# A change to a kernel

A Trainium2 kernel in Tile. Each change is traced through the code before it is run; then its result is given, and at the end why.

## The inputs

From the reference program:

~~~python
D_MODEL = 1024
BATCH = 1
SEQ = 256
DEPTH = 2
DEC_BATCH = 1
DEC_SEQ = 32
PAST_LEN = 128
CHUNK = 64
N_META = 16
QBLOCK = 128
MLA_HEADS = 4
MLA_Q_LORA = 256
MLA_KV_LORA = 128
MLA_NOPE = 64
MLA_ROPE = 32
MLA_V = 64
ROPE_THETA = 10000.0
SB_HEADS = 4
SB_DH = 64
DIFF_HEADS = 4
DIFF_DQK = 32
DIFF_DV = 64
DSA_HEADS = 4
DSA_DH = 64
IDX_HEADS = 8
IDX_DIM = 32
DSA_TOPK = 256
N_BRANCH = 4
BR_W = 256
D_FF = 4 * D_MODEL
T5_BUCKETS = 32
T5_MAX_DIST = 128
LN_EPS = 1e-5
RMS_EPS = 1e-6
NEG_INF = -1e30
DN_ALPHA = (2 * DEPTH) ** 0.25
DN_BETA = (8 * DEPTH) ** -0.25
IN_SIZES = (MLA_Q_LORA, MLA_KV_LORA, MLA_ROPE,
            SB_HEADS * SB_DH, SB_HEADS * SB_DH, SB_HEADS * SB_DH,
            DIFF_HEADS * 2 * DIFF_DQK, DIFF_HEADS * 2 * DIFF_DQK, DIFF_HEADS * DIFF_DV,
            DSA_HEADS * DSA_DH, DSA_HEADS * DSA_DH, DSA_HEADS * DSA_DH,
            IDX_HEADS * IDX_DIM, IDX_DIM, IDX_HEADS,
            N_BRANCH * D_MODEL)
D_IN = int(sum(IN_SIZES))
~~~

The reference program's inputs, by name, type and shape:

~~~text
x_prompt: float32 [1, 256, 1024]
x_sample: float32 [1, 32, 1024]
cache_mla_kv: float32 [2, 1, 128, 128]
cache_mla_pe: float32 [2, 1, 128, 32]
cache_sb_k: float32 [2, 1, 128, 4, 64]
cache_sb_v: float32 [2, 1, 128, 4, 64]
cache_diff_k: float32 [2, 1, 128, 4, 2, 32]
cache_diff_v: float32 [2, 1, 128, 4, 64]
cache_dsa_k: float32 [2, 1, 128, 4, 64]
cache_dsa_v: float32 [2, 1, 128, 4, 64]
cache_dsa_kidx: float32 [2, 1, 128, 32]
meta: float32 [16, 1024]
ln_in_g: float32 [1024]
ln_in_b: float32 [1024]
w_in: float32 [2, 1024, 7112]
mla_qnorm_g: float32 [2, 256]
mla_w_uq: float32 [2, 256, 384]
mla_kvnorm_g: float32 [2, 128]
mla_w_uk: float32 [2, 128, 4, 64]
mla_w_uv: float32 [2, 128, 4, 64]
diff_lambda: float32 [2, 4, 32]
diff_subln_g: float32 [2, 64]
rel_bias: float32 [32, 8]
w_br: float32 [2, 4, 256, 1024]
w_out: float32 [2, 1024, 1024]
ln1_g: float32 [2, 1024]
ln1_b: float32 [2, 1024]
w_ff1: float32 [2, 1024, 4096]
b_ff1: float32 [2, 4096]
w_ff2: float32 [2, 4096, 1024]
b_ff2: float32 [2, 1024]
ln2_g: float32 [2, 1024]
ln2_b: float32 [2, 1024]
~~~

## The kernel

This version passes the check below. Parts that the changes do not touch are left out, as marked.

~~~python
import math
from contextlib import ExitStack
import numpy as np
import concourse.bass as bass
import concourse.tile as tile
from concourse import mybir
from concourse._compat import with_exitstack
F32 = mybir.dt.float32
F32R = mybir.dt.float32r
BF16 = mybir.dt.bfloat16
AF = mybir.ActivationFunctionType
OP = mybir.AluOpType
AX = mybir.AxisListType
PSUM = bass.MemoryType.PSUM
L = 2
# ... lines 16 to 18 left out
NM, NP, NS, NPAST = 16, 256, 32, 128
TP = NM + NP
T = TP + NS
KW = TP + NPAST + NS
ALPHA = (2 * L) ** 0.25
RMS_EPS, LN_EPS = 1e-6, 1e-5
NEG = -1e30
# ... lines 26 to 28 left out
CG = [(16 + 64 * c, 80 + 64 * c) for c in range(4)]
C_ID, C_DUP64, C_DUP32, C_BLK, C_TRI, C_CS, C_SEL = 0, 128, 256, 384, 512, 640, 944
C_N = C_SEL + 16
P_LN = 16
# ... lines 33 to 39 left out
OUTS = {'y': (D, T), 'ckv': (L, 128, T), 'kpe': (L, 32, T), 'sbk': (L, 256, T), 'sbv': (L, T, 256),
        'dfk': (L, 256, T), 'dfv': (L, T, 256), 'dsk': (L, 256, T), 'dsv': (L, T, 256), 'ki': (L, 32, T)}
@with_exitstack
def trunk(ctx: ExitStack, tc, I, O):
    nc = tc.nc
    PE, ACT, DVE, POOL, SP = nc.tensor, nc.scalar, nc.vector, nc.gpsimd, nc.sync
    ep = lambda *a, **k: ctx.enter_context(tc.tile_pool(*a, **k))
    cst = ep(name="cst", bufs=1)
# ... lines 48 to 51 left out
    ctx.enter_context(tc.manual_schedule(engines={mybir.EngineType.PE}))
    def bank(name):
        return ps.tile([128, 512], F32, name=name, tag="mm", bufs=4)
    def bank2(name):
        return ps.tile([128, 2, 512], F32, name=name, tag="at", bufs=2)
    def tbank(name):
        return ps.tile([128, 512], F32, name=name, tag="mm", bufs=4)
    def a_tile(shape, name, dt=F32):
        return sb.tile(shape, dt, name=name, tag="a", bufs=8)
# ... lines 61 to 64 left out
    def e_tile(shape, name, dt=F32):
        return sb.tile(shape, dt, name=name, tag="e", bufs=7)
    def s_tile(shape, name):
        return sb.tile(shape, F32, name=name, tag="s", bufs=20)
    def behind(inst, first):
        if first is not None:
            tc.add_manual_dep(inst.ins, first.ins.name, mybir.DependencyInfo(
                mybir.DependencyClass.NoSync, mybir.DependencyReason.DATA), reason="issue order")
        return inst
    vec = cst.tile([128, P_LN + L * P_N], F32, name="vec")
    ACT.preload_act_table_set("natural_log_exp_and_others")
    con = cst.tile([128, C_N], F32, name="con")
    rb = g_tile([32, RL + 8], "rb")
    negf = e_tile([128, 512], "negf")
# ... lines 79 to 84 left out
    ones = cst.tile([128, 128], F32, name="ones")
    trir = cst.tile([128, 128], F32R, name="trir")
    DVE.memset(ones, 1.0 / D)
    nones = cst.tile([128, 128], F32R, name="nones")
    DVE.tensor_scalar(nones, ones, -1.0 * D, None, op0=OP.mult)
    negb = cst.tile([128, 512], BF16, name="negb")
    identb = cst.tile([128, 128], BF16, name="identb")
    xh = cst.tile([128, KT, T + 2], F32R, name="xh")
# ... lines 93 to 101 stand in the diff
    bias_m = [cst.tile([128, NM], F32, name=f"bm{b}") for b in range(2)]
# ... lines 103 to 108 stand in the diff
            tab = g_tile([128, 2, RL], "tab")
            p = bank2("tabp")
            for j in range(2):
                for half in range(2):
                    h = 4 * b + 2 * j + half
                    PE.matmul(p[64 * half:64 * half + 64, j, :RL], rb[:, RL + h:RL + h + 1].to_broadcast([32, 64]),
                              rb[:, 0:RL], start=True, stop=True)
            ACT.activation(tab, p[:, :, :RL], AF.Copy)
            base = dscr.offset + b * 2 * 128 * (RP + 1)
            for half in range(2):
                SP.dma_start(bass.AP(tensor=dscr.tensor, offset=base + half * 64 * (RP + 1) + (64 if half == 0 else 0),
# ... lines 120 to 122 left out
            for c in (3, 2, 1, 0):
                q0, w = CG[c]
                SP.dma_start(bias_c[b][c], bass.AP(tensor=dscr.tensor, offset=base + 64 + 271 - q0,
                                                   ap=[[RP, 128], [128 * (RP + 1), 2], [1, w]]))
            for t, w, k in ((bias_s[b], NPAST + NS, 271 - NPAST), (bias_m[b], NM, 271)):
                for j in range(2):
                    SP.dma_start(t[64 * j:64 * j + 64], bass.AP(
# ... lines 130 to 136 left out
    class Step:
        def __init__(self, l, name, i, mm, after=None, now=False, pre=None, mid=None, lo=DVE, hold=False, lag=1, one=None):
            self.l, self.c, self.mm, self.after, self.now, self.pre, self.mid, self.lo, self.hold, self.lag, self.one, self.n = (
                l, BLK[name][0] + i, mm, after, now, pre, mid, lo, hold, 0 if now else lag, one, 0)
    def load(st):
        st.raw = wp.tile([128, 1024], F32, name="raw", tag="raw", bufs=3)
        SP.dma_start(st.raw, I['w'][st.l, st.c])
    def split(st):
        st.hi = wp.tile([128, 1024], F32R, name="whi", tag="whi", bufs=3)
        ACT.activation(st.hi, st.raw, AF.Copy)
        st.lo_t = wp.tile([128, 1024], F32R, name="wlo", tag="wlo", bufs=3)
        st.lo.tensor_tensor(st.lo_t, st.raw, st.hi.bitcast(F32), OP.subtract)
    def mm3(out, st, wcol, mh, ml, start, stop):
        PE.matmul(out, st.hi[:, wcol], mh, start=start, stop=False)
        PE.matmul(out, st.hi[:, wcol], ml, start=False, stop=False)
        PE.matmul(out, st.lo_t[:, wcol], mh, start=False, stop=stop)
    def rsqrt(v, n, out=None):
        y = out if out is not None else e_tile([128, T], "y")[:, :n]
        ACT.activation(y, v, AF.Ln)
        ACT.activation(y, y, AF.Exp, scale=-0.5)
        DVE.scalar_tensor_tensor(v, v, -0.5, y, op0=OP.mult, op1=OP.mult)
        DVE.tensor_tensor(v, v, y, OP.mult)
        rsqrt.last = DVE.scalar_tensor_tensor(y, v, 1.5, y, op0=OP.add, op1=OP.mult)
        return y
    class Norm:
# ... lines 162 to 165 left out
        def rk(self, kt):
            return self.r[kt // 4][:, kt % 4, self.c0:T]
        def part(self, kt, eng, operand=True):
            if operand:
                self.operand_of(kt)
            self.sums(kt, eng, eng)
        def operand_of(self, kt):
            c0, g, r = self.c0, vec[:, self.g + kt:self.g + kt + 1], self.rk(kt)
# ... lines 174 to 180 left out
        def sums(self, kt, e2, e1):
# ... lines 182 to 186 left out
            else:
                sq = e_tile([128, T], "sq")[:, self.c0:]
# ... lines 189 to 191 left out
        def stats(self):
            c0 = self.c0
            p = bank2("st")
            for i in range(2):
                PE.matmul(p[:, i, c0:T], ones, self.s[i][:, c0:], start=True, stop=True)
            self.mu, self.rs = (s[:, c0:] for s in self.s)
            ACT.activation(self.mu, p[:, 0, c0:T], AF.Copy)
            v = e_tile([128, T], "v")[:, c0:]
            DVE.tensor_tensor(v, self.mu, self.mu, OP.mult)
            self.first = DVE.scalar_tensor_tensor(v, p[:, 1, c0:T], LN_EPS, v, op0=OP.add, op1=OP.subtract)
            rsqrt(v, T - c0, out=self.rs)
            self.last = rsqrt.last
        def center(self, kt, eng):
            i = eng.tensor_tensor(self.rk(kt), self.rk(kt), self.mu, OP.subtract)
            if eng is DVE:
                behind(i, self.first if kt < 3 else self.last)
        def scale(self, kt, eng):
            eng.tensor_tensor(self.rk(kt), self.rk(kt), self.rs, OP.mult)
        def gain(self, kt):
            DVE.scalar_tensor_tensor(self.rk(kt), self.rk(kt), vec[:, self.g + kt:self.g + kt + 1], self.rs,
                                     op0=OP.mult, op1=OP.mult)
        def operand(self, kt):
# ... lines 214 to 217 left out
        def fold(self, p, a, scale=1.0, bias=None):
            c0 = self.c0
            gb = s_tile([128, 2], "gb")
            DVE.tensor_scalar(gb[:, 0:1], p[:, T:T + 1], -1.0, None, op0=OP.mult)
            if bias is None:
                DVE.tensor_scalar(gb[:, 1:2], p[:, T + 1:T + 2], scale, None, op0=OP.mult)
            else:
                DVE.tensor_tensor(gb[:, 1:2], p[:, T + 1:T + 2], bias, OP.add)
            u = e_tile([128, T], "u")
            behind(DVE.scalar_tensor_tensor(u[:, a:], self.mu[:, a - c0:], gb[:, 0:1], p[:, a:T],
                                            op0=OP.mult, op1=OP.add), self.last)
            return u, gb[:, 1:2]
    norm = [None]
    def layer(l):
        c0 = 0 if l == 0 else NM
        pv = P_LN + l * P_N
        pcol = lambda k: vec[:, pv + k:pv + k + 1]
        nm = norm[0]
        R = {}
# ... lines 237 to 241 left out
        def feat(name, i, after, width, fold=False, **k):
            box = {}
            def one(st, kt, k):
# ... lines 245 to 247 left out
                PE.matmul(box['p'][:, w], (st.lo_t if k == 2 else st.hi)[:, 128 * kt:128 * kt + 128],
                          (xl if k == 1 else xh)[:, kt, w], start=st.n == 0, stop=st.n == 3 * KT - 1)
                st.n += 1
            def mm(st, half):
                for kt in range(4 * half, 4 * half + 4):
                    for k in range(3):
                        one(st, kt, k)
            k['one'] = one
            return add(name, i, mm, lambda st: after(box['p']), **k)
        def q_after(dst, scale, nrm):
            def after(p):
                if nrm is None:
                    ACT.activation(dst()[:, c0:T], p[:, c0:T], AF.Copy, scale=scale)
                else:
                    u, b = nrm.fold(p, c0, scale)
                    DVE.tensor_tensor(u[:, c0:], u[:, c0:], nrm.rs[:, c0 - nrm.c0:], OP.mult)
                    ACT.activation(dst()[:, c0:T], u[:, c0:], AF.Identity, scale=scale, bias=b)
            return after
        def k_after(t, j, out_name, past):
            def after(p):
                k = t()
                ACT.activation(k[:, j, 0:TP], p[:, 0:TP], AF.Copy)
                DVE.tensor_copy(k[:, j, TP + NPAST:KW], p[:, TP:T])
                o = O[out_name][l].rearrange("(j p) t -> p j t", p=128)
                SP.dma_start(o[:, j, 0:TP], k[:, j, 0:TP])
                SP.dma_start(o[:, j, TP:T], k[:, j, TP + NPAST:KW])
            return after
        def v_steps(blk, key, **kw):
            def after(i):
                def f(p):
                    t = R[key, i] = sb.tile([128, T], F32, name="vf", tag="vf", bufs=2)
                    ACT.activation(t, p[:, 0:T], AF.Copy)
                    done.add((key, i))
                return f
            for i in range(2):
                feat(blk, i, after(i), 'k', **kw)
        def lane_v():
            for key, out_name, past in (('VC', 'dfv', 2), ('VD', 'dsv', 0), ('VB', 'sbv', 1)):
                for i in range(2):
# ... lines 287 to 305 stand in the diff
        hr = lambda h: slice(64 * (h % 2), 64 * (h % 2) + 64)
        def scores(g, qf, kf):
            p = bank2("sc")
            if g in ('s', 'm'):
                q0, k0, w = (TP, TP, NPAST + NS) if g == 's' else (0, 0, NM)
                for h in range(4):
                    PE.matmul(p[32 * h:32 * h + 32, 0, :w], qf(h, slice(q0, q0 + 32)), kf(h, slice(k0, k0 + w)),
                              start=True, stop=True)
                return p[:, 0:1, :w], w
            q0, w = CG[g]
            for j in range(2):
                for half in range(2):
                    h = 2 * j + half
                    PE.matmul(p[64 * half:64 * half + 64, j, :w], qf(h, slice(q0, q0 + 64)), kf(h, slice(0, w)),
                              start=True, stop=True)
            return p[:, :, :w], w
        def softmax(src, n, w):
# ... lines 323 to 325 left out
            e = e_tile([128, 2, w], "e")
            for j in range(n):
                ACT.activation(e[:, j], src[:, j], AF.Exp, bias=mx[:, j:j + 1], accum_out=sm[:, j:j + 1])
            rc = s_tile([128, 2], "rc")
            DVE.reciprocal(rc[:, :n], sm[:, :n])
            for j in range(n):
                DVE.tensor_scalar(e[:, j], e[:, j], rc[:, j:j + 1], None, op0=OP.mult)
            return e
        def put_pt(g, e, w):
            p = tbank("tp")
            def turn(c, j, k0, kn):
                off = 0 if kn > 64 or k0 == 0 else 64
                PE.transpose(p[0:off + kn, c:c + 128], e[:, j, k0 - off:k0 + kn], ident)
                return p[off:off + kn]
# ... lines 340 to 346 stand in the diff
                DVE.tensor_copy(PT0[0:16, :, 0:16], p[0:16, 0:128].rearrange("k (h q) -> k h q", h=4)[:, :, 0:16])
                return
            q0 = CG[g][0]
            tiles = [(PT0, 0, 0, min(w, 128))]
            if w > 128:
                tiles.append((PT1, 80, 128, min(w, 240) - 128))
            if w > 240:
                tiles.append((PT2, 208, 240, 32))
            for t in (tiles[:2], tiles[2:]):
                if t and t[0][0] is PT2:
                    yield
                    p = tbank("tp")
                rows = [[turn(256 * i + 128 * j, j, k0, kn) for j in range(2)][0]
                        for i, (_, _, k0, kn) in enumerate(t)]
                for i, (pt, qoff, k0, kn) in enumerate(t):
                    dst = pt[0:kn, :, q0 - qoff:q0 - qoff + 64]
# ... lines 363 to 374 left out
                        yield from put_pt(*a)
                yield
            for a in q:
                if a:
                    yield from put_pt(*a)
                yield
# ... lines 381 to 389 stand in the diff
            for i in range(n):
                for half in range(2):
                    vv, pp, a, b = tt[half][i]
                    PE.matmul(p[64 * half:64 * half + 64, j, a:b], vv, pp, start=i == 0, stop=True,
                              skip_group_check=True)
        def av(terms):
# ... lines 396 to 399 left out
        def o_put(key, src):
            o = R[key] = o_tile([128, 2, 2, T], key, F32R)
            ACT.activation(o[:, 0, :, c0:], src, AF.Copy)
            DVE.tensor_tensor(o[:, 1, :, c0:], src, o[:, 0, :, c0:].bitcast(F32), OP.subtract)
            done.add(key)
# ... lines 405 to 411 left out
        def rope(p, scale, a, out):
            DVE.scalar_tensor_tensor(out, p[64:96, a:T], scale, CS[64:96, a:], op0=OP.mult, op1=OP.mult)
            t = e_tile([128, T], "t2")[64:96, a:]
            DVE.scalar_tensor_tensor(t, p[96:128, a:T], scale, CS[96:128, a:], op0=OP.mult, op1=OP.mult)
            POOL.tensor_tensor(out, out, t, OP.add)
        def misc_after(p):
            kiT = R['DK'][:, 2]
            for qd in range(4):
# ... lines 420 to 422 left out
                (ACT.activation(dst[:, TP + NPAST:KW], p[0:32, TP:T], AF.Copy) if qd % 2 else
                 DVE.tensor_copy(dst[:, TP + NPAST:KW], p[0:32, TP:T]))
            SP.dma_start(O['ki'][l][:, 0:TP], kiT[0:32, 0:TP])
            SP.dma_start(O['ki'][l][:, TP:T], kiT[0:32, TP + NPAST:KW])
            wiT = R['wiT'] = e_tile([128, T], "wiT")
# ... lines 428 to 431 left out
            SP.dma_start(O['kpe'][l], KPE[64:96])
            done.add('misc')
        def lane_d():
# ... lines 435 to 438 left out
            pw = tbank("pw")
            for c in range(4):
                for par in range(2):
                    PE.matmul(pw[64 * par:64 * par + 64, 4 * c:4 * c + 4], wiT[32:64, CG[c][0]:CG[c][0] + 64],
                              con[32:64, C_SEL + 4 * par:C_SEL + 4 * par + 4], start=True, stop=True)
            for qd in range(4):
                PE.matmul(pw[32 * qd:32 * qd + 32, 16:18], wiT[32:64, TP:T],
# ... lines 446 to 449 left out
            for g, w in [(g, CG[g][1]) for g in range(4)] + [('s', NPAST + NS)]:
# ... lines 451 to 457 left out
            def index(g, part, acc, w):
# ... lines 459 to 465 left out
                else:
                    q0 = CG[g][0]
# ... lines 468 to 533 left out
        def lane_c():
# ... lines 535 to 543 left out
            DVE.tensor_scalar(lam[:, 3:4], pcol(P_SUB), 1.0 - lam_init, None, op0=OP.mult)
# ... lines 545 to 548 left out
            def rows(src, bias, w, out):
                s = e_tile([128, 2, w], "s")
                DVE.tensor_tensor(s, src, bias[:, None, :].to_broadcast([128, 2, w]), OP.add)
# ... lines 552 to 554 left out
                for i in range(2):
                    ACT.activation(s[:, i], s[:, i], AF.Exp, bias=mx[:, i:i + 1], accum_out=sm[:, i:i + 1])
                rc = s_tile([128, 2], "rc2")
                DVE.reciprocal(rc, sm)
                DVE.tensor_tensor(rc[:, 1:2], rc[:, 1:2], lam[:, 2:3], OP.mult)
                DVE.tensor_scalar(s[:, 0], s[:, 0], rc[:, 0:1], None, op0=OP.mult)
                DVE.scalar_tensor_tensor(out, s[:, 1], rc[:, 1:2], s[:, 0], op0=OP.mult, op1=OP.add)
            def front(u):
                g, j = u
                p = bank2("sc")
                if g in ('s', 'm'):
                    q0, k0, w = (TP, TP, NPAST + NS) if g == 's' else (0, 0, NM)
                    for h in range(4):
                        for i in range(2):
                            r = 64 * (h % 2) + 32 * i
                            PE.matmul(p[32 * h:32 * h + 32, i, :w], CQ[r:r + 32, h // 2, q0:q0 + 32],
                                      CK[r:r + 32, h // 2, k0:k0 + w], start=True, stop=True)
                    bias = bias_s[0] if g == 's' else bias_m[0]
                else:
                    q0, w = CG[g]
                    for i in range(2):
                        for half in range(2):
                            r = 64 * half + 32 * i
                            PE.matmul(p[64 * half:64 * half + 64, i, :w], CQ[r:r + 32, j, q0:q0 + 64],
                                      CK[r:r + 32, j, 0:w], start=True, stop=True)
                    bias = bias_c[0][g][:, j]
                if j == 0:
                    cur['e'] = e_tile([128, 2, w], "e")
                rows(p[:, :, :w], bias, w, cur['e'][:, j])
# ... lines 584 to 593 left out
            for j in range(2):
                sq = e_tile([128, T], "sqc")
                ACT.activation(sq[:, c0:], po[:, j, c0:T], AF.Square)
                sqs.append(sq)
            yield
            pr = bank2("rms")
            for j in range(2):
                PE.matmul(pr[:, j, c0:T], blk64, sqs[j][:, c0:], start=True, stop=True)
            for j in range(2):
                v = e_tile([128, T], "v")[:, c0:]
                DVE.tensor_scalar(v, pr[:, j, c0:T], RMS_EPS, None, op0=OP.add)
                rs = rsqrt(v, T - c0)
                DVE.scalar_tensor_tensor(oc[:, j], oc[:, j], lam[:, 3:4], rs, op0=OP.mult, op1=OP.mult)
            yield
            o_put('oC', oc)
# ... lines 609 to 616 stand in the diff
                tt = []
                hi = o_tile([128, 2, 512], "thi", F32R)
# ... lines 619 to 626 stand in the diff
                    t = e_tile([128, 512], "t")
                    ACT.activation(t, z, AF.Abs)
                    ACT.activation(t, t, AF.Exp, scale=-1.0)
                    ACT.activation(t, t, AF.Ln, bias=1.0)
                    DVE.scalar_tensor_tensor(t, z, 0.0, t, op0=OP.max, op1=OP.add)
                    th, tl = hi[:, half], sb.tile([128, 512], F32R, name="tl", tag="tl", bufs=2)
                    ACT.activation(th, t, AF.Copy)
                    DVE.tensor_tensor(tl, t, th.bitcast(F32), OP.subtract)
# ... lines 635 to 638 left out
                a = a_tile([128, 2, 512], "aB")
                for half in range(2):
                    z = pz[:, half]
                    mm = lambda w, o, t: PE.matmul(o, w, t, start=False, stop=True, skip_group_check=True)
                    for t in tt[half]:
                        mm(trir, z, t)
# ... lines 645 to 651 stand in the diff
            yield from need('VB')
            vt = R['VB']
# ... lines 654 to 662 stand in the diff
            t = R['ckr'] = R['lat'][:, 0]
            ACT.activation(t, p[:, 0:T], AF.Copy)
            sq = R['cks'] = R['lat'][:, 1]
            ACT.activation(sq, p[:, 0:T], AF.Square)
            done.add('ackv')
        def cq_after(j):
            def after(p):
# ... lines 670 to 673 left out
                sq = R['cqs'][j] = R['lat'][:, 2 + j]
                ACT.activation(sq[:, c0:], p[:, c0:T], AF.Square)
# ... lines 676 to 678 left out
        def lane_a0():
            yield from need('ackv')
            wt = g_tile([128, 512 + KW], "wt")
            wu, ckv = wt[:, 0:512], wt[:, 512:512 + KW]
            SP.dma_start(wu, I['wu'][l])
            SP.dma_start(ckv[:, TP:TP + NPAST], I['pckv'][l])
            pr = tbank("rms")
            PE.matmul(pr[:, 0:T], ones, R['cks'], start=True, stop=True)
            v = e_tile([128, T], "v")
            DVE.tensor_scalar(v, pr[:, 0:T], 8.0, RMS_EPS, op0=OP.mult, op1=OP.add)
            rs = rsqrt(v, T)
            for (a, b, o0) in ((0, TP, 0), (TP, T, TP + NPAST)):
                DVE.scalar_tensor_tensor(ckv[:, o0:o0 + b - a], R['ckr'][:, a:b], pcol(P_KVN), rs[:, a:b],
                                         op0=OP.mult, op1=OP.mult)
            SP.dma_start(O['ckv'][l][:, 0:TP], ckv[:, 0:TP])
            SP.dma_start(O['ckv'][l][:, TP:T], ckv[:, TP + NPAST:KW])
            yield
            yield from need('acq')
            pr = tbank("rms")
            for j in range(2):
                PE.matmul(pr[:, c0:T], ones, R['cqs'][j][:, c0:], start=j == 0, stop=j == 1)
            v = e_tile([128, T], "v")[:, c0:]
            DVE.tensor_scalar(v, pr[:, c0:T], 4.0, RMS_EPS, op0=OP.mult, op1=OP.add)
            rs = rsqrt(v, T - c0)
            cq = R['cq']
            for j in range(2):
                DVE.scalar_tensor_tensor(cq[:, j, c0:], cq[:, j, c0:], pcol(P_QN + j), rs, op0=OP.mult, op1=OP.mult)
            cqr = R['cqr'] = g_tile([128, 2, 2, T], "cqr", F32R)
            ACT.activation(cqr[:, 0, :, c0:], cq[:, :, c0:], AF.Copy)
            DVE.tensor_tensor(cqr[:, 1, :, c0:], cq[:, :, c0:], cqr[:, 0, :, c0:].bitcast(F32), OP.subtract)
# ... lines 709 to 711 left out
            KA = R['KA'] = [a_tile([96, 2, KW], f"KA{i}") for i in range(2)]
            for h in range(4):
                kk = KA[h // 2][64:96, h % 2]
                POOL.tensor_copy(kk[:, 0:TP], R['KPE'][64:96, 0:TP])
                POOL.tensor_copy(kk[:, TP + NPAST:KW], R['KPE'][64:96, TP:T])
                SP.dma_start(kk[:, TP:TP + NPAST], I['ppe'][l])
            for j in range(2):
                p = tbank("kn")
                for half in range(2):
                    h = 2 * j + half
                    PE.matmul(p[64 * half:64 * half + 64, 0:KW], wu[:, 64 * h:64 * h + 64], ckv, start=True, stop=True)
# ... lines 723 to 739 stand in the diff
            yield from take('A')
            QA, KA, vt = R['QA'], R['KA'], R['VA']
            def front(g):
                src, w = scores(g, lambda h, c: QA[:, h, c], lambda h, c: KA[h // 2][:, h % 2, c])
                return g, softmax(src, src.shape[1], w), w
            yield from pipeline(GROUPS, front)
            po = av(av_pt(vt))
            lock[0] = None
            o_put('oA', po[:, :, c0:T])
        def uq_mm(st, half):
            assert 'cqr' in done, cur_step
            if half == 0:
                R['QA'] = a_tile([96, 4, T], "QA")
            cqr, QA, sc = R['cqr'], R['QA'], 96.0 ** -0.5
            for h in (0, 1) if half == 0 else (2, 3):
# ... lines 755 to 758 left out
                ACT.activation(QA[0:64, h, c0:], p[0:64, c0:T], AF.Copy, scale=sc)
# ... lines 760 to 762 left out
        def d_pre():
            R['DQ'] = a_tile([128, 4, T], "DQ")
            qq = a_tile([128, 4, T], "CBQ")
            R['CQ'], R['BQ'] = qq[:, 0:2], qq[:, 2:4]
        def mark(f, key):
            def after(p):
                f(p)
                done.add(key)
            return after
        qcol = lambda key, j: (lambda: R[key][:, j])
        feat('qi', 0, q_after(qcol('DQ', 2), 1.0, nm), 'q', fold=True, pre=lambda: d_pre(), hold=True,
             lag=1 if l else 2)
        feat('qi', 1, mark(q_after(qcol('DQ', 3), 1.0, nm), 'qi'), 'q', fold=True, mid=(lambda: nm.stats()) if l else None)
        def apply1():
            for kt in range(8):
                nm.center(kt, DVE)
        def apply2():
            for kt in range(8):
                nm.gain(kt)
        feat('dq', 0, q_after(qcol('DQ', 0), 0.125, nm), 'q', fold=True, pre=apply1 if l else None,
             mid=None if l else (lambda: nm.stats()), lo=POOL if l else DVE)
# ... lines 784 to 787 left out
        feat('bq', 0, q_after(qcol('BQ', 0), 0.125, nm), 'q', fold=True, lo=POOL)
        feat('bq', 1, mark(q_after(qcol('BQ', 1), 0.125, nm), 'BQ'), 'q', fold=True)
        def misc_pre():
            for kt in range(8):
                nm.operand(kt)
            if c0:
                POOL.memset(R['BQ'][:, :, 0:c0], 0.0)
            R['DK'] = a_tile([128, 3, KW], "DK")
            SP.dma_start(R['DK'][:, 2, TP:TP + NPAST], I['pki'][l])
            SP.dma_start(R['DK'][:, 0:2, TP:TP + NPAST], I['pk'][l, 0])
# ... lines 798 to 800 left out
        def ck_pre():
            R['CK'] = a_tile([128, 2, KW], "CK")
            SP.dma_start(R['CK'][:, :, TP:TP + NPAST], I['pk'][l, 2])
# ... lines 804 to 808 left out
            R['BK'] = a_tile([128, 2, KW], "BK")
# ... lines 810 to 829 left out
        def br_step(n, i, first=False, last=False):
            def mm(st, half):
                assert ('o' + 'ABCD'[n]) in done and ('g', n, i) in done, (cur_step, done, n)
                if first and i == 0 and half == 0:
                    merged.extend(a_tile([128, 4, T], "mg") for _ in range(2))
                if last and half == 0:
                    R['mh', i], R['ml', i] = (a_tile([128, 4, T], k, F32R) for k in ("mh", "ml"))
                o = R['o' + 'ABCD'[n]]
                for dd in (0, 1) if half == 0 else (2, 3):
                    p = bank("br")
                    for k in range(2):
                        mm3(p[:, c0:T], st, slice(512 * k + 128 * dd, 512 * k + 128 * dd + 128),
                            o[:, 0, k, c0:], o[:, 1, k, c0:], k == 0, k == 1)
                    gg, mg = gates[n, i][:, dd, c0:], merged[i][:, dd, c0:]
                    if first:
                        DVE.tensor_tensor(mg, p[:, c0:T], gg, OP.mult)
                    else:
                        DVE.tensor_tensor(gg, p[:, c0:T], gg, OP.mult)
                        (DVE if last and dd == 3 else POOL).tensor_tensor(mg, mg, gg, OP.add)
                    if last:
                        h, lo = R['mh', i][:, dd, c0:], R['ml', i][:, dd, c0:]
                        ACT.activation(h, mg, AF.Copy)
                        DVE.tensor_tensor(lo, mg, h.bitcast(F32), OP.subtract)
# ... lines 853 to 866 left out
        br_step(3, 0, first=True)
        br_step(3, 1, first=True)
# ... lines 869 to 874 left out
        br_step(0, 0, last=True)
        br_step(1, 1)
        gate_step(0, 7, now=True)
        br_step(0, 1, last=True)
        n1 = {}
        def out_step(d):
            box = {}
            def mm(st, half):
                if half == 0:
                    box['p'] = bank("op")
                if d == 0 and half == 0:
                    R['r'] = [a_tile([128, 4, T], "r") for _ in range(2)]
                    n1['n'] = Norm(R['r'], c0, pv + P_L1G, pv + P_L1B)
                for kt in range(4 * half, 4 * half + 4):
                    mm3(box['p'][:, c0:T], st, slice(128 * kt, 128 * kt + 128), R['mh', kt // 4][:, kt % 4, c0:],
                        R['ml', kt // 4][:, kt % 4, c0:], kt == 0, kt == KT - 1)
            def after(st):
                n = n1['n']
                r = n.rk(d)
                DVE.scalar_tensor_tensor(r, xl[:, d, c0:T].bitcast(F32), ALPHA, box['p'][:, c0:T],
                                         op0=OP.mult, op1=OP.add)
                DVE.scalar_tensor_tensor(r, xh[:, d, c0:T].bitcast(F32), ALPHA, r, op0=OP.mult, op1=OP.add)
                n.part(d, DVE if d == 7 else POOL)
            add('out', d, mm, after, now=d == 7, hold=d == 0)
        for d in range(8):
            out_step(d)
        hh = lambda part, f: R['ht'][f // 4, part][:, f % 4, c0:]
        def ff1_step(f):
            box = {}
            def mm(st, half):
                if half == 0:
                    box['p'] = bank("f1")
                    if f == 0:
                        R['ht'] = {}
                    if f % 4 == 0:
                        al = o_tile if f < 8 else a_tile if f < 20 else g_tile
                        for part in range(2):
                            R['ht'][f // 4, part] = al([128, 4, T], "ht", F32R)
                for kt in range(4 * half, 4 * half + 4):
                    mm3(box['p'][:, c0:T + 2], st, slice(128 * kt, 128 * kt + 128), xh[:, kt, c0:], xl[:, kt, c0:],
                        kt == 0, kt == KT - 1)
            def after(st):
                n = n1['n']
                u, b = n.fold(box['p'], c0, bias=pcol(P_F1B + f))
                u = u[:, c0:]
                POOL.tensor_tensor(u, u, n.rs, OP.mult)
                def rest():
                    ACT.activation(u, u, AF.Relu, bias=b)
                    ACT.activation(u, u, AF.Square)
                    ACT.activation(hh(0, f), u, AF.Copy)
                    DVE.tensor_tensor(hh(1, f), u, hh(0, f).bitcast(F32), OP.subtract)
                later.append(rest)
                if 4 <= f < 20 and f % 2 == 0:
                    d = (f - 4) // 2
                    n.center(d, POOL)
                    n.scale(d, POOL)
                    DVE.tensor_scalar(n.rk(d), n.rk(d), R['ag'][:, 0, d:d + 1], R['ag'][:, 1, d:d + 1],
                                      op0=OP.mult, op1=OP.add)
            def mid():
                if f == 1:
                    n1['n'].stats()
            def pre():
                if f == 3:
                    ag = R['ag'] = sb.tile([128, 2, 8], F32, name="ag", tag="ag", bufs=1)
                    DVE.tensor_scalar(ag[:, 0], vec[:, pv + P_L1G:pv + P_L1G + 8], ALPHA, None, op0=OP.mult)
                    DVE.scalar_tensor_tensor(ag[:, 1], vec[:, pv + P_L1B:pv + P_L1B + 8], ALPHA,
                                             vec[:, pv + P_F2B:pv + P_F2B + 8], op0=OP.mult, op1=OP.add)
            add('ff1', f, mm, after, now=f == 31, pre=pre, mid=mid, hold=f == 0)
        for f in range(32):
            ff1_step(f)
        def ff2_step(d, cidx):
            def mm(st, half):
                if half == 0 and cidx == 0:
                    R['p2'] = bank("f2")
                    if d == 0:
                        last = l + 1 == L
                        n1['m'] = Norm(R['r'], c0, pv + P_L2G, pv + P_L2B)
                        norm[0] = n1['m']
                for i in range(4 * half, 4 * half + 4):
                    f = 8 * cidx + i
                    mm3(R['p2'][:, c0:T], st, slice(128 * i, 128 * i + 128), hh(0, f), hh(1, f), f == 0, f == 31)
                if half == 1 and cidx == 3:
                    R['pp', d] = R['p2']
# ... lines 958 to 964 stand in the diff
                ff2_step(d, cidx)
        lanes = [lane_v(), lane_d(), chain(lane_c(), lane_b(), lane_a()), lane_a0()]
        return lanes
    def chain(*gens):
        for g in gens:
            yield from g
            if TRACE:
                print('  part', g.__name__, cur_step[0])
            yield
    warm = bank("warm")
    for _ in range(20):
        PE.matmul(warm[:, 0:128], nones, nones, start=True, stop=True)
    cur_step = [0]
    r0 = [a_tile([128, 4, T], "x") for _ in range(2)]
# ... lines 979 to 989 left out
    for l in range(L):
# ... lines 991 to 996 left out
    SP.dma_start(vec, I['vec'])
    def load_x(kt):
        SP.dma_start(r0[kt // 4][:, kt % 4], xr[:, kt])
    def load_half(st, h):
# ... lines 1001 to 1003 left out
        SP.dma_start(st.raw[:, c], I['w'][st.l, st.c, :, c])
    def split_half(st, h):
# ... lines 1006 to 1010 left out
        DVE.tensor_tensor(st.lo_t[:, c], st.raw[:, c], st.hi[:, c].bitcast(F32), OP.subtract)
# ... lines 1012 to 1020 left out
    SP.dma_start(rb[:, 0:RL], I['oh'])
    SP.dma_start(rb[:, RL:RL + 8], I['rb'])
    SP.dma_start(con, I['con'])
    SP.dma_start(negf, I['neg'])
    t_of = {}
    for n, a in enumerate(START):
# ... lines 1027 to 1031 left out
    for st in (A, B):
        for kt in range(8):
            for k in range(3):
                order.append((max(t_of[kt], t_of[st, kt // 4]) + (0, 0.3, 0.3)[k], st is B, kt, k, st))
    order.sort(key=lambda o: o[:4])
    def start(st, half):
        if half == 1:
            for _, _, kt, k, s in order:
                s.one(s, kt, k)
    A.mm, B.mm = (lambda st, half: None), start
    for kt in range(8):
# ... lines 1043 to 1045 left out
    for i, st in enumerate(queue):
# ... lines 1047 to 1068 left out
        st.mm(st, 0)
        if prev is not None and prev.hold:
            prev.mm(prev, 1)
# ... lines 1072 to 1074 left out
        if not st.hold:
            st.mm(st, 1)
        active = [g for g in active if g not in dead]
        for f in later:
            f()
        later.clear()
        if st.after:
            pending.append((i + st.lag, st))
        while pending and pending[0][0] <= i:
            s = pending.pop(0)[1]
            s.after(s)
# ... lines 1086 to 1103 stand in the diff
    large = 8 + (np.log(nf / np.float32(8)) / np.float32(math.log(16.0)) * np.float32(8)).astype(np.int32)
    return np.where(rel > 0, 16, 0) + np.where(n < 8, n, np.minimum(large, 15))
def _consts():
    c = np.zeros((128, C_N), np.float32)
    i = np.arange(128)
    c[:, C_ID:C_ID + 128] = np.eye(128)
    c[:, C_DUP64:C_DUP64 + 128] = (i[:, None] % 64 == i[None] % 64)
# ... lines 1111 to 1113 left out
    inv = np.float32(10000.0) ** (-np.arange(16, dtype=np.float32) / np.float32(16))
    pos = np.concatenate([np.arange(TP), NM + NPAST + np.arange(NS)]).astype(np.float32)
    ang = (pos[:, None] * inv[None]).astype(np.float32).T
    c[64:96, C_CS:C_CS + T] = np.concatenate([np.cos(ang)] * 2)
    c[96:128, C_CS:C_CS + T] = np.concatenate([-np.sin(ang), np.sin(ang)])
    for s in range(4):
        for par in range(2):
            c[32 + 2 * s + par, C_SEL + 4 * par + s] = 1.0 / 16
    for s in range(2):
        for qd in range(4):
            c[32 + 4 * s + qd, C_SEL + 8 + 2 * qd + s] = 1.0 / 16
# ... lines 1125 to 1135 stand in the diff
    x = np.concatenate([f['meta'], f['x_prompt'][0], f['x_sample'][0]], 0)
    w_in = f['w_in']
    sizes = dict(cq=256, ckv=128, kpe=32, bq=256, bk=256, bv=256, Cq=256, Ck=256, Cv=256,
                 dq=256, dk=256, dv=256, qi=256, ki=32, wi=8, gate=4096)
    o, off = 0, {}
    for k, n in sizes.items():
        off[k] = w_in[:, :, o:o + n]
        o += n
    W = np.zeros((L, NCH, 128, 1024), np.float32)
    def put(name, i, blk):
        W[:, BLK[name][0] + i] = blk
    def feat(a):
        return a.reshape(L, 8, 128, 128).transpose(0, 2, 1, 3).reshape(L, 128, 1024)
    kpe = off['kpe']
    sw = np.concatenate([kpe[..., 16:], kpe[..., :16]], -1)
    misc = np.concatenate([off['ki'], off['wi'], np.zeros((L, D, 24), np.float32), kpe, sw], -1)
    put('misc', 0, feat(misc))
    for name, src in (('qi', 'qi'), ('dq', 'dq'), ('dk', 'dk'), ('cq', 'Cq'), ('ck', 'Ck'), ('bq', 'bq'),
                      ('bk', 'bk'), ('acq', 'cq'), ('ackv', 'ckv'), ('gate', 'gate'), ('dv', 'dv'), ('cv', 'Cv'),
# ... lines 1155 to 1157 left out
    u = f['mla_w_uq'].reshape(L, 256, 4, 96)
    u = np.concatenate([u, u[..., 80:96], u[..., 64:80]], -1)
    put('uq', 0, u.reshape(L, 2, 128, 512).transpose(0, 2, 1, 3).reshape(L, 128, 1024))
    a = f['w_br'].reshape(L, 4, 2, 128, 2, 512).transpose(0, 1, 4, 3, 2, 5).reshape(L, 8, 128, 1024)
# ... lines 1162 to 1166 left out
    a = f['w_ff2'].reshape(L, 4, 8, 128, 8, 128).transpose(0, 4, 1, 3, 2, 5).reshape(L, 32, 128, 1024)
    for i in range(32):
        put('ff2', i, a[:, i])
    vec = np.zeros((128, P_LN + L * P_N), np.float32)
    col = lambda a: np.asarray(a).reshape(-1, 128).T
    vec[:, 0:8], vec[:, 8:16] = col(f['ln_in_g']), col(f['ln_in_b'])
    for l in range(L):
        b = P_LN + l * P_N
        for o0, a in ((P_QN, f['mla_qnorm_g'][l]), (P_KVN, f['mla_kvnorm_g'][l]),
                      (P_SUB, np.concatenate([f['diff_subln_g'][l]] * 2)), (P_L1G, f['ln1_g'][l]),
# ... lines 1177 to 1179 left out
            vec[:, b + o0:b + o0 + c.shape[1]] = c
    con, neg, oh = _consts()
    pk = np.stack([f[n].reshape(L, NPAST, 256).transpose(0, 2, 1).reshape(L, 2, 128, NPAST).transpose(0, 2, 1, 3)
                   for n in ('cache_dsa_k', 'cache_sb_k', 'cache_diff_k')], 1)
    pv = np.stack([f[n].reshape(L, NPAST, 256) for n in ('cache_dsa_v', 'cache_sb_v', 'cache_diff_v')], 1)
    ki = f['cache_dsa_kidx'][:, 0].transpose(0, 2, 1)
    wu = np.concatenate([f['mla_w_uk'].reshape(L, 128, 256), f['mla_w_uv'].reshape(L, 128, 256)], -1)
    ins = {'x': x.T, 'w': W, 'vec': vec, 'con': con, 'neg': neg, 'lam': f['diff_lambda'], 'oh': oh, 'rb': f['rel_bias'], 'pk': pk, 'pv': pv,
           'pki': np.concatenate([ki] * 4, 1), 'ppe': f['cache_mla_pe'][:, 0].transpose(0, 2, 1),
           'pckv': f['cache_mla_kv'][:, 0].transpose(0, 2, 1), 'wu': wu}
    return {k: np.ascontiguousarray(v, dtype=np.float32) for k, v in ins.items()}
def _unpack(r):
    y = r['y'].T
    tr = lambda n: r[n].transpose(0, 2, 1)
    rows = {'ckv': tr('ckv'), 'kpe': tr('kpe'), 'sbk': tr('sbk'), 'sbv': r['sbv'], 'dfk': tr('dfk'),
            'dfv': r['dfv'], 'dsk': tr('dsk'), 'dsv': r['dsv'], 'ki': tr('ki')}
    shp = {'ckv': (128,), 'kpe': (32,), 'sbk': (4, 64), 'sbv': (4, 64), 'dfk': (4, 2, 32), 'dfv': (4, 64),
           'dsk': (4, 64), 'dsv': (4, 64), 'ki': (32,)}
    out = [y[NM:TP][None], y[TP:][None]]
    for a, b in ((0, TP), (TP, T)):
        for n in ('ckv', 'kpe', 'sbk', 'sbv', 'dfk', 'dfv', 'dsk', 'dsv', 'ki'):
            out.append(rows[n][:, a:b].reshape((L, 1, b - a) + shp[n]))
    return tuple(np.ascontiguousarray(o) for o in out)
# ... lines 1203 to 1207 left out
    I = {k: nc.dram_tensor("in_" + k, v.shape, F32, kind="ExternalInput").ap() for k, v in arrays.items()}
# ... lines 1209 to 1213 left out
~~~

## The check

Each version is built for the chip and then run in the instruction-level simulator with its race detector on. The run must end, and the outputs must be finite and agree with the reference within bounds. A version can fail by a data race, a semaphore race, a deadlock, NaN or inf, wrong values, a read of memory that it has not written, or a refusal by the build. The simulator fills memory that was never written with NaN and refuses most reads of bytes that still belong to an earlier tile. Tile gives a tile its slot at its first write; tiles of one tag take their slots in the order in which the code first writes them, while other ready work may be reordered; a deadlock over slots is found when the kernel is built. The race detector takes semaphore waits and drains, with what follows from them, as order. Queue order serves between TensorE's matmuls and transposes, except in the row-tile case below; on another engine it does not order a compute instruction's write after an earlier compute instruction's read, whatever the distance. It also counts as data races, when nothing orders them, two engines on one PSUM bank and 32-partition quadrant, reads included; two matmuls from different row tiles of one tiling mode into one bank and quadrant; and two Pool instructions in which different Q7 cores both read or both write the same 16 partitions, the cores being counted from each operand's start partition. A wait on an engine's compute instruction covers its earlier compute instructions. Most reads of SBUF or PSUM bytes last written under another tensor's name are refused, padding included.

## Change 1, to the kernel above

~~~diff
--- before.py
+++ after.py
@@ -93,9 +93,8 @@
     xl = cst.tile([128, KT, T + 2], F32R, name="xl")
     PT0 = cst.tile([128, 4, TP], F32, name="PT0")
     PT1 = cst.tile([128, 4, 192], F32, name="PT1")
-    PT2 = cst.tile([32, 4, 64], F32, name="PT2")
+    PT2 = cst.tile([64, 4, 96], F32, name="PT2")
     PTP = cst.tile([128, 4, 32], F32, name="PTP")
-    PTN = cst.tile([32, 4, 32], F32, name="PTN")
     dscr = dr.tile([2, 2, 128, RP + 1], F32, name="dscr")
     bias_c = [[cst.tile([128, 2, w], F32, name=f"bc{b}{c}") for c, (_, w) in enumerate(CG)] for b in range(2)]
     bias_s = [cst.tile([128, NPAST + NS], F32, name=f"bs{b}") for b in range(2)]
@@ -103,6 +102,7 @@
     def setup_lane():
         POOL.memset(PT0, 0.0)
         POOL.memset(PT1, 0.0)
+        POOL.memset(PT2, 0.0)
         yield
         yield
         for b in (1, 0):
@@ -287,19 +287,18 @@
                     yield from need((key, i))
                     t = R[key, i]
                     if i == 0:
-                        vt = R[key] = a_tile([128, 5, 256], key)
+                        vt = R[key] = a_tile([128, 4, 256], key)
                         SP.dma_start(vt[:, 3], I['pv'][l, past])
                     c = slice(128 * i, 128 * i + 128)
                     p = tbank("vp")
                     for ti, t0 in enumerate((0, 128, 176)):
                         PE.transpose(p[:, 128 * ti:128 * ti + 128], t[:, t0:t0 + 128], ident)
                     ACT.activation(vt[:, 0:2, c], p[:, 0:256].rearrange("p (a b) -> p a b", a=2), AF.Copy)
-                    DVE.tensor_copy(vt[0:32, 2, c], p[64:96, 256:384])
-                    DVE.tensor_copy(vt[0:32, 4, c], p[96:128, 256:384])
+                    DVE.tensor_copy(vt[0:64, 2, c], p[64:128, 256:384])
                 o = O[out_name][l]
                 SP.dma_start(o[0:256].rearrange("(a p) c -> p a c", p=128), vt[:, 0:2])
                 SP.dma_start(o[256:272], vt[16:32, 2])
-                SP.dma_start(o[272:304], vt[0:32, 4])
+                SP.dma_start(o[272:304], vt[32:64, 2])
                 done.add(key)
                 yield
         GROUPS = [3, 2, 1, 0, 's'] + (['m'] if l == 0 else [])
@@ -340,7 +339,7 @@
             if g == 's':
                 a, b = turn(0, 0, 0, 128), turn(128, 0, 128, 32)
                 ACT.activation(PTP.rearrange("k h q -> k (h q)"), a[:, 0:128], AF.Copy)
-                DVE.tensor_copy(PTN.rearrange("k h q -> k (h q)"), b[:, 128:256])
+                DVE.tensor_copy(PT2[32:64, :, 64:96], b[:, 128:256].rearrange("k (h q) -> k h q", h=4))
                 return
             if g == 'm':
                 PE.matmul(p[0:16, 0:128], e[:, 0, 0:16], ident, start=True, stop=True)
@@ -381,9 +380,8 @@
         def av_pt(vt):
             return lambda h: [(vt[:, 0, 64 * h:64 * h + 64], PT0[:, h, c0:TP], c0, TP),
                               (vt[:, 1, 64 * h:64 * h + 64], PT1[:, h], 80, TP),
-                              (vt[0:32, 2, 64 * h:64 * h + 64], PT2[:, h], 208, TP),
-                              (vt[:, 3, 64 * h:64 * h + 64], PTP[:, h], TP, T),
-                              (vt[0:32, 4, 64 * h:64 * h + 64], PTN[:, h], TP, T)]
+                              (vt[0:64, 2, 64 * h:64 * h + 64], PT2[:, h], 208, T),
+                              (vt[:, 3, 64 * h:64 * h + 64], PTP[:, h], TP, T)]
         def av_pair(p, j, terms):
             tt = [terms(2 * j), terms(2 * j + 1)]
             n = len(tt[0])
@@ -609,8 +607,8 @@
         def lane_b():
             yield from need('BK', 'BQ')
             BQ, BK = R['BQ'], R['BK']
-            PIECES = ((0, 128, 0, TP, 0), (128, 128, 128, TP, 272), (240, 32, 240, TP, 416),
-                      (TP, 128, TP, T, 448), (TP + NPAST, 32, TP, T, 480))
+            PIECES = ((0, 0, 128, 0, TP, 0), (0, 128, 128, 128, TP, 272), (0, 240, 32, 240, TP, 416),
+                      (32, TP + NPAST, 32, TP, T, 448), (0, TP, 128, TP, T, 480))
             aw = []
             for j in range(2):
                 pz = bank2("z")
@@ -619,8 +617,8 @@
                 for half in range(2):
                     PE.matmul(pz[:, half], identb, negb, start=True, stop=True, skip_group_check=True)
                     r = slice(64 * half, 64 * half + 64)
-                    for k0, kn, qa, qb, o0 in PIECES:
-                        PE.matmul(pz[0:kn, half, o0:o0 + qb - qa], BK[r, j, k0:k0 + kn], BQ[r, j, qa:qb],
+                    for p0, k0, kn, qa, qb, o0 in PIECES:
+                        PE.matmul(pz[p0:p0 + kn, half, o0:o0 + qb - qa], BK[r, j, k0:k0 + kn], BQ[r, j, qa:qb],
                                   start=False, stop=True, skip_group_check=True)
                 for half in range(2):
                     z = pz[:, half]
@@ -645,7 +643,7 @@
                         mm(nones, z[:, 128:272], t[:, 272:416])
                         mm(nones[0:32], z[:, 128:416].rearrange("k (a q) -> k a q", a=2)[:, :, 112:144],
                            t[0:32, None, 416:448].to_broadcast([32, 2, 32]))
-                        mm(nones[0:32], z[:, 448:480], t[0:32, 480:512])
+                        mm(nones[0:64], z[:, 480:512], t[0:64, 448:480])
                 ACT.activation(a, pz, AF.Exp)
                 aw += [a[:, 0], a[:, 1]]
                 yield
@@ -654,9 +652,8 @@
             po = av(lambda h: [
                 (vt[:, 0, 64 * h:64 * h + 64], aw[h][:, c0:272], c0, TP),
                 (vt[:, 1, 64 * h:64 * h + 64], aw[h][:, 272:416], 128, TP),
-                (vt[0:32, 2, 64 * h:64 * h + 64], aw[h][0:32, 416:448], 240, TP),
-                (vt[:, 3, 64 * h:64 * h + 64], aw[h][:, 448:480], TP, T),
-                (vt[0:32, 4, 64 * h:64 * h + 64], aw[h][0:32, 480:512], TP, T)])
+                (vt[0:64, 2, 64 * h:64 * h + 64], aw[h][0:64, 416:480], 240, T),
+                (vt[:, 3, 64 * h:64 * h + 64], aw[h][:, 480:512], TP, T)])
             o_put('oB', po[:, :, c0:T])
         def ckv_after(p):
             R['lat'] = g_tile([128, 4, T], "lat")
@@ -723,17 +720,15 @@
                 ACT.activation(KA[j][0:64, 0], p[0:64, 0:KW], AF.Copy)
                 DVE.tensor_copy(KA[j][0:64, 1], p[64:128, 0:KW])
                 yield
-            vt = R['VA'] = a_tile([128, 5, 256], "VA")
+            vt = R['VA'] = a_tile([128, 4, 256], "VA")
             p = bank2("va")
-            for i, (k0, kn) in enumerate(((0, 128), (128, 128), (240, 32), (TP, 128))):
-                PE.matmul(p[0:kn, i // 2, 256 * (i % 2):256 * (i % 2) + 256], ckv[:, k0:k0 + kn], wu[:, 256:512],
-                          start=True, stop=True)
+            for k0, p0, kn, i in ((0, 0, 128, 0), (128, 0, 128, 1), (240, 0, 32, 2), (TP + NPAST, 32, 32, 2),
+                                  (TP, 0, 128, 3)):
+                PE.matmul(p[p0:p0 + kn, i // 2, 256 * (i % 2):256 * (i % 2) + 256], ckv[:, k0:k0 + kn],
+                          wu[:, 256:512], start=True, stop=True)
             ACT.activation(vt[:, 0:2], p[:, 0].rearrange("p (a b) -> p a b", a=2), AF.Copy)
-            DVE.tensor_copy(vt[0:32, 2], p[0:32, 1, 0:256])
+            DVE.tensor_copy(vt[0:64, 2], p[0:64, 1, 0:256])
             DVE.tensor_copy(vt[:, 3], p[:, 1, 256:512])
-            p = tbank("va")
-            PE.matmul(p[0:32, 0:256], ckv[:, TP + NPAST:KW], wu[:, 256:512], start=True, stop=True)
-            DVE.tensor_copy(vt[0:32, 4], p[0:32, 0:256])
             done.add('VA')
         def lane_a():
             yield from need('QA', 'VA')
@@ -958,7 +953,11 @@
             def after(st):
                 m = n1['m']
                 DVE.tensor_tensor(m.rk(d), m.rk(d), R['pp', d][:, c0:T], OP.add)
-                m.part(d, DVE if d == 7 else POOL, operand=l + 1 < L)
+                if d == 7 and l + 1 == L:
+                    m.sq = e_tile([128, T], "sq")[:, c0:]
+                    ACT.activation(m.sq, m.rk(7), AF.Square)
+                else:
+                    m.part(d, DVE if d == 7 else POOL, operand=l + 1 < L)
             add('ff2', 4 * d + cidx, mm, after if cidx == 3 else None, now=d == 7)
         for d in range(8):
             for cidx in range(4):
@@ -1086,18 +1085,28 @@
         prev = st
     assert not active
     m = norm[0]
-    m.stats()
+    p = [tbank("st")[:, m.c0:T] for _ in range(2)]
+    for i in (1, 0):
+        PE.matmul(p[i], ones, m.s[i][:, m.c0:], start=True, stop=False)
+    for i, last in ((0, m.rk(7)), (1, m.sq)):
+        PE.matmul(p[i], ones, last, start=False, stop=True)
+    m.mu, m.rs = (s[:, m.c0:] for s in m.s)
+    v, mm = (e_tile([128, T], k)[:, m.c0:] for k in ("v", "mm"))
+    ACT.activation(mm, p[0], AF.Square)
+    DVE.tensor_copy(m.mu, p[0])
+    m.first = m.last = DVE.scalar_tensor_tensor(v, p[1], LN_EPS, mm, op0=OP.add, op1=OP.subtract)
+    rsqrt(v, T - m.c0, out=m.rs)
+    for kt in (4, 5, 6, 7, 0, 1, 2, 3):
+        m.center(kt, POOL if kt >= 4 else DVE)
     yo = O['y'].rearrange("(k p) t -> p k t", p=128)
-    for kt in range(8):
-        m.center(kt, POOL if kt % 4 == 3 else DVE)
-    for kt in range(8):
-        m.gain(kt)
-        b = vec[:, m.b + kt:m.b + kt + 1]
-        if kt % 4 == 3:
-            POOL.tensor_scalar(m.rk(kt), m.rk(kt), b, None, op0=OP.add)
+    for n, kt in enumerate((0, 4, 1, 2, 5, 3, 6, 7)):
+        m.scale(kt, POOL if kt in (4, 5) else DVE)
+        g, b = (vec[:, o + kt:o + kt + 1] for o in (m.g, m.b))
+        if kt in (6,):
+            DVE.tensor_scalar(m.rk(kt), m.rk(kt), g, b, op0=OP.mult, op1=OP.add)
         else:
-            ACT.activation(m.rk(kt), m.rk(kt), AF.Identity, bias=b)
-        SP.dma_start(yo[:, kt, NM:], m.rk(kt))
+            ACT.activation(m.rk(kt), m.rk(kt), AF.Identity, bias=b, scale=g)
+        (SP if n % 2 else ACT).dma_start(yo[:, kt, NM:], m.rk(kt))
 def _t5_bucket(rel):
     n = np.abs(rel)
     nf = np.maximum(n, 1).astype(np.float32)
@@ -1125,11 +1134,12 @@
     b = _t5_bucket(np.arange(RL) - 271)
     oh = np.zeros((32, RL), np.float32)
     oh[b, np.arange(RL)] = 1.0
-    neg = np.zeros((128, 512), np.float32)
-    for k0, kn, q0, q1, o0 in ((0, 128, 0, TP, 0), (128, 112, 128, TP, 272), (240, 32, 240, TP, 416)):
-        k, q = k0 + i[:, None], np.arange(q0, q1)[None]
-        neg[:, o0:o0 + q1 - q0] = np.where((k < q) & (i[:, None] < kn), 0.0, NEG)
-    neg[:, 480:512] = np.where(i[:, None] < np.arange(32)[None], 0.0, NEG)
+    neg = np.full((128, 512), NEG, np.float32)
+    neg[:, 480:512] = 0.0
+    for p0, pn, k0, q0, q1, o0 in ((0, 128, 0, 0, TP, 0), (0, 112, 128, 128, TP, 272), (0, 32, 240, 240, TP, 416),
+                                   (32, 32, TP, TP, T, 448)):
+        k, q = k0 + np.arange(pn)[:, None], np.arange(q0, q1)[None]
+        neg[p0:p0 + pn, o0:o0 + q1 - q0] = np.where(k < q, 0.0, NEG)
     return c, neg, oh
 def _layout(inp):
     f = {k: np.asarray(v) for k, v in inp.items()}
~~~

### Trace

1. Hunks in order.
- `PT2` grows to [64, 4, 96]; `PTN` goes. `setup_lane` adds `POOL.memset(PT2, 0.0)`.
- `lane_v`: `vt` has 4 slabs; one copy `vt[0:64, 2, c] <- p[64:128, 256:384]`; last store from `vt[32:64, 2]`.
- `put_pt('s')`: the copy goes to `PT2[32:64, :, 64:96]` from `b[:, 128:256]` (tag "mm").
- `av_pt`: 4 terms, the third over 64 rows, columns 208..T.
- `lane_b`: `PIECES` gains `p0`; carry matmul and `av` terms move (tag "at").
- `lane_a0`: the fifth V matmul joins `bank2("va")` at partitions 32:64.
- `ff2` `after`: last `d` of last layer writes `m.sq` (tag "e") and skips `part`.
- Tail: `m.stats()` replaced by two "mm" banks, four matmuls, ACT Square, DVE copy; new centre, scale and store order.
- `_consts`: `neg` rebuilt.

2. `lane_v`. TP = 272, T = 304, KW = 432. The third transpose takes tokens 176..303, so partition 64 is token 240 and partition 96 is token 272. `vt[0:32, 2]` holds 240..271 and `vt[32:64, 2]` holds 272..303. `o[272:304] <- vt[32:64, 2]` is right and `o[256:272] <- vt[16:32, 2]` is unchanged. Both `i` trips write their half of the columns before the stores. The copy has one input, in PSUM.

3. `put_pt('s')`. w = 160. First call `turn(0, 0, 0, 128)`: kn > 64, off = 0, 128 rows into columns 0:128. Second call `turn(128, 0, 128, 32)`: kn = 32 and k0 = 128, so off = 64. The transpose reads `e[:, 0, 64:160]` into `p[0:96, 128:256]` and returns `p[64:96]`, keys 128..159, the 32 new sample keys. The new copy reads quadrant 2 of PSUM and writes `PT2[32:64, :, 64:96]`, shape [32, 4, 32] on both sides. Row 32+k matches `vt[32+k, 2]`. The ACT copy of `a` into `PTP` reads columns 0:128 of the same bank on all quadrants, as before. Two engines on one tile's bank are serialised by Tile's same-bank tracking, so this pair stays ordered.

4. `PT2` contents. Group 3 writes `pt[0:32, :, q0-208 : q0-208+64]` with q0 = 208, so rows 0:32, columns 0:64. Group 's' writes rows 32:64, columns 64:96. The blocks rows 32:64 by columns 0:64 and rows 0:32 by columns 64:96 come only from the memset and stay zero. `setup_lane` is yielded through before attention, and the tile dependency orders the memset before the reads. The three Pool memsets all start at partition 0, so core k writes the same partitions in each, and they name different tensors. The call site of `setup_lane` is left out.

5. `av_pair` with the new terms. Term 0 (`start=True`) covers c0..272 and clears the written-bits of the bank on the two quadrants of that half. Term 1 adds on 80..272. Term 2 covers 208..304, 96 columns matching `PT2[:, h]`. It adds on 208..272, where bits are set, and overwrites on 272..304, where bits are clear. The Trainium skill, PSUM — Partial Sum Buffer, states that a matmul without `first_mm` adds or overwrites element by element according to the bit. Term 3 then adds the past keys on 272..304. Does the K = 64 matmul make a row-tile conflict? Its operands start at partition 0, like the old K = 32 ones and the K = 128 ones, so no second row tile of one mode enters.

6. `lane_b` scores. `identb × negb` with `start=True` fills all 512 columns and sets every bit. Piece 4 writes `pz[32:64, half, 448:480]` from `BK[r, j, 400:432]` against `BQ[r, j, 272:304]`. Piece 5 writes `pz[0:128, half, 480:512]` from past keys 272:400. Half 0 uses rows 0:64 and bank 0, half 1 rows 64:128 and bank 1, so the different row tiles use different banks.

7. `neg`. Columns 0:272 are strict causal on 128 rows. Columns 272:416 have rows 0:112 causal and the rest NEG. Columns 416:448 have rows 0:32 causal and rows 32.. NEG. Columns 448:480 have rows 32:64 causal with k = 272+r, q = 272+c, and all other rows NEG. Columns 480:512 are zero. This equals the old table with the sample block moved. For z near NEG, `t` = max(z, 0) + ln(1 + exp(-|z|)) = 0, so masked rows add nothing in `trir`. Within rows 32:64 the triangle keeps its order. The carry `mm(nones[0:64], z[:, 480:512], t[0:64, 448:480])` sums rows 0:64, of which 0:32 are zero, onto the past keys. `aw[h][0:64, 416:480]` spans queries 240..304, and its off blocks are exp of about NEG, zero.

8. `lane_a0`. i = 2 gives bank 1, columns 0:256, first on partitions 0:32 and then on 32:64, different quadrants. i = 3 writes columns 256:512 on all partitions with `start=True`, which clears bits and leaves data. `p[0:64, 1, 0:256]` is fully written before the copy. All five matmuls have K = 128.

9. `ff2` tail. For d = 7 of layer 1, `part` is skipped, so `s[0]` and `s[1]` hold slabs 0..6, provided `sums` accumulates per slab. Its body is partly left out. `m.sq` is written by ACT after the DVE add on `rk(7)`. Tag "e" has 7 slots. After this point only `m.sq`, `v` and `mm` are allocated, since `rsqrt` receives `out`. Three live tiles fit.

10. Final statistics. `p[0]` and `p[1]` are separate tiles of tag "mm" (4 slots), so separate banks. `R['pp', 7]` is released by its DVE add, which needs no later slot. Order on PE: `p[1]` start, `p[0]` start, `p[0]` += ones·rk(7), `p[1]` += ones·sq. Each start clears only its own bank, so the interleaved groups stay intact. c0 = 16 gives 288 columns, below 512. Operands are F32 like those of `stats`. The results are the mean and the mean of squares over 8 slabs.

11. Is `p[0]` read by two engines at once? `ACT.activation(mm, p[0], AF.Square)` and `DVE.tensor_copy(m.mu, p[0])` touch the same bank and all quadrants, and the Trainium skill, PSUM — Partial Sum Buffer, counts read against read as a collision. Both are views of one pool tile, and Tile serialises any same-bank pair of two engines within a tensor, so DVE waits on ACT. `m.mu` overwrites `s[0]` and `rs` overwrites `s[1]`, each after the PE read by tile dependency. The `scalar_tensor_tensor` has one PSUM input, `p[1]`.

12. Centre and scale. `center` on DVE for kt 0..3 adds a NoSync edge behind `m.first`, a DVE instruction that does not depend on them, so no cycle forms. For kt = 3 the edge to it exists because `m.last` is set to the same instruction. `center(7, POOL)` writes `rk(7)` after the PE read. Pool operands are SBUF, all from partition 0 over 128 partitions, so each core stays on its own rows. Each kt gets (r − mu)·rs, then g·x + b, through ACT with pointer `scale` and `bias` or through DVE for kt = 6 with two F32 pointers. The list (0, 4, 1, 2, 5, 3, 6, 7) covers all eight slabs, and plain DMAs from ACT are legal.

13. Space. `PT2` goes from 1024 to 1536 bytes per partition and `PTN` frees 512, net zero. `vt` shrinks from 5120 to 4096 bytes.

14. Weighing. No step found a certain fault. The riskiest new access is the double read of `p[0]` in step 11, closed by both reads going through the one `tbank("st")` tile. Next come the mixed add-and-overwrite of term 2, closed by `start=i == 0`, and the unseen `sums`. The forecast is a pass.

Verdict before the run: it passes the check (chance of passing: 77 in 100).

### Result

The version passed the check.

## Why change 1 passed

A near version failed with a data race:

~~~text
PsumBankConflict: PSUM bank conflict (core 0): PE WRITE(z_1944) and the earlier PE WRITE(z_1944) both use PSUM bank 4, partitions 0-31, and nothing orders them: the earlier instruction is PE instruction #1022 and engine PE is only synchronized with PE instructions through #977. PSUM collision: two Tensor Engine matmuls from different row tiles (stationary operands at SBUF partitions 0 and 32, tiling mode 32x128) write the same PSUM bank quadrant (partitions 0-127 and 0-127) without ordering. The PE array runs different row tiles of one tiling mode concurrently; on trn2 this is NRT error 1004 (PSUM_COLLISION) at 4 or more fp32 columns per matmul and silently wrong sums at 1-2 columns.
[cut]
~~~

From that version to this one:

~~~diff
--- before.py
+++ after.py
@@ -644,5 +644,5 @@
                         mm(nones[0:32], z[:, 128:416].rearrange("k (a q) -> k a q", a=2)[:, :, 112:144],
                            t[0:32, None, 416:448].to_broadcast([32, 2, 32]))
-                        mm(nones[32:64], z[:, 480:512], t[32:64, 448:480])
+                        mm(nones[0:64], z[:, 480:512], t[0:64, 448:480])
                 ACT.activation(a, pz, AF.Exp)
                 aw += [a[:, 0], a[:, 1]]
~~~

The most fragile place is the carry matmul in `lane_b`. The change moves the sample block to partitions 32:64, so the direct form is `mm(nones[32:64], z[:, 480:512], t[32:64, 448:480])`. The near version did that: a 32-row stationary operand at partition 32, likely paired with the preceding `mm(nones[0:32], z[:, 128:416]...)` at partition 0. Both write partitions 0-127 of the same bank of `pz`. The message names stationary operands at partitions 0 and 32, tiling mode 32x128, in one bank. The rule is in the message and in the Trainium skill, PSUM — Partial Sum Buffer: different row tiles of one tiling mode must not write one bank and quadrant unordered, and disjoint columns do not help. In the earlier kernel both 32-row matmuls used `nones[0:32]`, one row tile, so queue order served.

The passing line `mm(nones[0:64], z[:, 480:512], t[0:64, 448:480])` starts at partition 0 with 64 rows, so no second 32-row tile enters. The extra rows add nothing: `neg` holds NEG on rows 0:32 of columns 448:480, which makes `t` zero there. The pass covers the simulator only; a chip run is not run.

The trace in hindsight. Step 7 quoted the deciding line, `nones[0:64]`, but checked only its values (rows 0:32 zero). The row-tile question was asked in step 5 for `av_pair` and in step 6 for the score matmuls, never for the carry matmul, so the real risk was closed without being seen. Step 14 ranked the double read of `p[0]` first and omitted the carry. Steps 4 and 9 rested on left-out lines, the `setup_lane` call and the body of `sums`. The pass settles both in the simulator, along with the serialised reads of steps 3 and 11 and the mixed add and overwrite of step 5.

To carry over. When a change moves a block to another partition offset, check the start partition and row count of the stationary operand of each matmul that reads it, against the other matmuls writing the same PSUM bank and quadrant. Widening the operand to start at partition 0 is sound only where the extra rows add nothing unwanted to the output, as here, where `t` is zero in them.
